# A change to a kernel

A Trainium2 kernel in raw Bass. Each change is traced through the code before it is run; then its result is given, and at the end why.

## The inputs

From the reference program:

~~~python
D_MODEL = 1024
BATCH = 1
SEQ = 512
DEPTH = 2
DEC_BATCH = 1
DEC_SEQ = 1024
PAST_LEN = 128
EPS = 1e-6
N_EVEN = (DEPTH + 1) // 2
N_ODD = DEPTH // 2
W_A = D_MODEL
S5_GROUP = 16
S5_GROUPS = W_A // S5_GROUP
S5_STATE = 64
MLA_HEADS = D_MODEL // 128
MLA_NOPE = 128
MLA_ROPE = 64
MLA_V = 128
W_B = MLA_HEADS * MLA_V
Q_LORA = (3 * D_MODEL) // 8
KV_LORA = D_MODEL // 4
ROPE_THETA = 10000.0
Q_BLOCK = 128
MLA_SCALE = (MLA_NOPE + MLA_ROPE) ** -0.5
W_C = D_MODEL
MLSTM_HEADS = 4
MLSTM_DH = W_C // MLSTM_HEADS
CONV_WIDTH = 3
CONV_PAD = CONV_WIDTH // 2
W_D = D_MODEL
GLA_HEADS = 4
GLA_DK_TOTAL = W_D // 2
GLA_DK = GLA_DK_TOTAL // GLA_HEADS
GLA_DV = W_D // GLA_HEADS
GATE_RANK = 16
GATE_TAU = 16.0
CHUNK = 64
EVEN_SPLITS = (W_A, W_A, Q_LORA, KV_LORA, MLA_ROPE, W_B)
IN_EVEN = sum(EVEN_SPLITS)
ODD_SPLITS = (W_C, W_C, W_C, W_C, 4 * MLSTM_HEADS, GLA_DK_TOTAL, GLA_DK_TOTAL, W_D, W_D, 2 * GATE_RANK)
IN_ODD = sum(ODD_SPLITS)
F32 = jnp.float32
~~~

## The kernel

This version passes the check below. Parts that the changes do not touch are left out, as marked.

~~~python
from contextlib import ExitStack
import math
import numpy as np
import concourse.bass as bass
from concourse import mybir
F32 = mybir.dt.float32
F32R = mybir.dt.float32r
ALU = mybir.AluOpType
ACT = mybir.ActivationFunctionType
AX_X = mybir.AxisListType.X
AX_XY = mybir.AxisListType.XY
P = 128
D = 1024
KT = D // P
LP, LS = 512, 1024
T = LP + LS
# ... lines 17 to 22 left out
QL, KVL, ROPE = 384, 256, 64
CW = QL + KVL + ROPE
HEADS, NOPE, VD = 8, 128, 128
MLA_SCALE = (NOPE + ROPE) ** -0.5
G5, GC, ST = 64, 16, 64
CH = 8
NCS, NCP = LS // CH, LP // CH
IN_ODD = 7216
O_U, O_V, O_O, O_Z, O_G, O_Q, O_K, O_VD, O_ZD, O_LR = 0, 1024, 2048, 3072, 4096, 4112, 4624, 5136, 6160, 7184
MH, MD = 4, 256
# ... lines 33 to 38 left out
class Stage:
# ... lines 40 to 45 left out
    def over(self):
# ... lines 47 to 57 left out
    def sb(self, name, shape, dt=F32):
        return self.ctx.enter_context(self.nc.sbuf_tensor(f"{self.tag}_{name}", shape, dt))
    def ps(self, name, shape):
        return self.ctx.enter_context(self.nc.psum_tensor(f"{self.tag}_{name}", shape, F32))
    def sem(self, name):
        self.sems.append(self.ctx.enter_context(self.nc.semaphore(f"{self.tag}_{name}")))
        return self.sems[-1]
# ... lines 65 to 75 left out
class GluStart:
    CHUNK = (1, 2, 0)
    F0 = 4
    AHEAD = 12
    def __init__(self, nc, d, outer):
# ... lines 81 to 88 left out
        self.raw_in = [outer.sem(f"raw_in{u}") for u in range(4)]
        self.first_in = [outer.sem(f"first_in{k}") for k in range(KT)]
        self.ghi_done, self.glo_done, self.whi_done, self.w_ready, self.grp_done = (
            outer.sem(x) for x in ("ghi_done", "glo_done", "whi_done", "w_ready", "grp_done"))
# ... lines 93 to 106 left out
class AttentionStart:
    KC = 5
    def __init__(self, nc, outer):
# ... lines 110 to 119 stand in the diff
            eng.wait_ge(self.y_out[k], 16 * 6 * D // W256 // 4)
def even_front(nc, d, after):
    NPAIR = G5 // 2
    Q = 2 * NPAIR
    TC = CH * GC
    NC = NCS + NCP
# ... lines 126 to 140 left out
    NG = len(order)
# ... lines 142 to 152 left out
    with Stage(nc, "ef") as s:
# ... lines 154 to 164 left out
        warm = s.sb("warm", [P, 2])
# ... lines 166 to 203 left out
        after.bank = pb
        const_in, s5_in, warm_set, warm_done = (s.sem(x) for x in ("const_in", "s5_in", "warm_set", "warm_done"))
# ... lines 206 to 222 left out
        with s.block() as block:
            @block.sync
            def _(sp):
# ... lines 226 to 260 left out
                def lag_load(b):
# ... lines 262 to 264 left out
                    for t in range(CH):
                        at = (CH - 1 - t) * GC
                        sp.dma_start(wt[t * GC:(t + 1) * GC, :, :],
                                     d["lagrow"][4 * b:4 * b + 4, :, at:at + TC].rearrange("g c n -> c g n")).then_inc(wt_in, 16)
                w_load(0)
                x_load(0)
                sp.dma_start(ident[:, :], d["ident"][:, :]).then_inc(const_in, 16)
                sp.dma_start(gcol[:, :], d["pre_col"][0]).then_inc(const_in, 16)
# ... lines 273 to 305 left out
                for k in range(KT):
                    sp.dma_start(after.wraw[:, k, :], after.w[k, :, :, 0:W256]).then_inc(after.first_in[k], 16)
# ... lines 308 to 314 left out
            def _(pool):
# ... lines 316 to 328 left out
                pool.memset(warm[:, :], 1.0).then_inc(warm_set, 1)
# ... lines 330 to 353 left out
                for k in range(KT):
                    pool.wait_ge(after.whi_done, k + 1)
                    pool.tensor_tensor(grouped(after.wlo[:, k:k + 1, :]), by_group(after.wraw[:, k:k + 1, :]),
                                       grouped(after.whi[:, k:k + 1, :]).bitcast(F32), ALU.subtract).then_inc(after.w_ready, 1)
            @block.scalar
            def _(act):
# ... lines 360 to 396 left out
                def block_diag(b):
# ... lines 398 to 400 left out
                    for h in range(2):
                        r = slice(64 * h, 64 * h + 64)
                        for x, sign in enumerate((1.0, -1.0)):
                            one = bp[r, x, 0, 0, TC - GC:TC]
                            both = bass.AP(one.tensor, one.offset, [one.ap[0], (TC + GC, 2), (TC, 2), (1, GC)])
                            act.activation(bbd[b % 2][r, x, :, :, h * GC:(h + 1) * GC], both, ACT.Copy, scale=sign).then_inc(bbd_done, 1)
# ... lines 407 to 502 left out
            def _(dve):
# ... lines 504 to 645 left out
                def turns(b):
# ... lines 647 to 649 left out
                    for dr in range(2):
                        at = slice(NCP, NC) if dr == 0 else slice(0, NCS)
# ... lines 652 to 748 left out
                for k in range(KT):
                    dve.wait_ge(after.ghi_done, k + 1)
                    tt(after.glo[:, k, :], after.raw[k % 4][:, :], after.ghi[:, k, :].bitcast(F32), ALU.subtract).then_inc(after.glo_done, 1)
            @block.tensor
            def _(pe):
# ... lines 754 to 784 left out
                def lag(b):
# ... lines 786 to 790 left out
                    for x in range(2):
                        for dr in range(2):
                            for j in range(2):
                                at = 64 * dr + 32 * j
# ... lines 795 to 813 left out
                def chunk_out(b):
# ... lines 815 to 819 left out
                    for j in range(2):
# ... lines 821 to 823 left out
                        for x in range(2):
                            for dr in range(2):
                                at = GC * (1 - dr)
# ... lines 827 to 833 left out
                pe.wait_ge(const_in, 32)
# ... lines 835 to 868 left out
                for f in range(after.F0):
                    pe.wait_ge(after.w_ready, f + 1)
                    pe.wait_ge(after.glo_done, f + 1)
                    for h in range(2):
                        after.product(pe, f, h)
def glu(nc, d, start, after):
    NW, NG, KC = D // W256, 6, 5
    TG = NW * NG
    chunk, F0 = start.CHUNK, start.F0
    order = [(0, h, c) for c in chunk for h in range(2)] + [(t, h, c) for t in range(1, NW) for h in range(2) for c in chunk]
    NORM, SQUARE = (8, 12, 18), (3, 7, 13)
    with Stage(nc, "gl") as s:
# ... lines 881 to 884 left out
        cf = [s.sb(f"cf{u}", [P, KC, 512]) for u in range(2)]
# ... lines 886 to 890 left out
        s.sb("gap", [P, 424])
# ... lines 892 to 911 left out
        def cut(c):
            return slice(c * 512, (c + 1) * 512)
        def made(t, h):
            return KT + 2 * (t - 1) + h + 1 if t else KT
        with s.block() as block:
            @block.sync
            def _(sp):
# ... lines 919 to 921 left out
                def latents(i):
                    if i >= 2:
                        sp.wait_ge(cf_out[i % 2], 16)
                    sp.dma_start(cf[i % 2][:, :, :], d["q2"][0:KC * P, cut(chunk[i])].rearrange("(k p) t -> p k t", p=P)).then_inc(cf_in[i % 2], 16)
# ... lines 926 to 943 left out
                for g in range(4, TG):
# ... lines 945 to 949 left out
                    if g - 5 in NORM:
                        i = NORM.index(g - 5)
                        sp.wait_ge(cn_done, KC * (i + 1))
                        sp.dma_start(d["q2"][0:KC * P, cut(chunk[i])].rearrange("(k p) t -> p k t", p=P), cf[i % 2][:, :, :]).then_inc(cf_out[i % 2], 16)
                        if i == 0:
                            latents(2)
                    if g == TG - 2:
                        sp.wait_ge(grp_done, 3 * NG)
                        sp.wait_ge(w_ready, made(2, 1))
                        for u, done in enumerate((after.first_in, after.second_in)):
# ... lines 960 to 966 stand in the diff
                    sp.wait_ge(cf_out[u], 32 - 16 * u)
            @block.gpsimd
# ... lines 969 to 986 left out
            def _(act):
# ... lines 988 to 1001 left out
                def square(i):
# ... lines 1003 to 1005 left out
                    act.activation(sq[:, :, :], cf[i % 2][:, :, :], ACT.Square).then_inc(sq_done, 1)
# ... lines 1007 to 1039 left out
            def _(dve):
# ... lines 1041 to 1045 left out
                def normed(i):
                    a = acc[i % 2]
                    for x, n in enumerate((QL, KVL)):
                        dve.wait_ge(ss_mm, 2 * i + x + 1)
                        dve.tensor_scalar(a[:, cut(x)], a[:, cut(x)], 1.0 / n, EPS, ALU.mult, ALU.add).then_inc(ms_done, 1)
# ... lines 1051 to 1059 left out
                def joined(g):
                    t, h, c = order[g]
                    k = 2 * t + h
                    dve.wait_ge(glo_done, (chunk.index(c) + 1) * KT)
# ... lines 1064 to 1081 left out
            def _(pe):
                def squares(i):
# ... lines 1084 to 1088 left out
                    for x, k in enumerate((0, 3)):
                        pe.matmul(acc[i % 2][:, cut(x)], ones[:, :], sq[:, k, :], start=True, stop=True).then_inc(ss_mm, 1)
# ... lines 1091 to 1122 left out
def attention(nc, d, ahead, start):
    KC = 5
    STEPS = 12 * HEADS
    chunk = (1, 2, 0)
# ... lines 1127 to 1149 left out
    opening = [("k", 0, 1), ("q", 0, 1), ("r", 0, 1), ("k", 0, 2), ("q", 0, 2), ("r", 0, 2)]
# ... lines 1151 to 1164 left out
    roped = {x: i for i, x in enumerate([x for x in opening if x[0] == "r"])}
    with Stage(nc, "at") as s:
        chi, clo = s.sb("chi", [P, KC, T], F32R), s.sb("clo", [P, KC, T], F32R)
# ... lines 1168 to 1170 left out
        assert ahead.bytes <= 4 * (2 * KC * T + 2 * KC * P + 3 * 4 * VD)
        ident = s.sb("ident", [P, P])
        st = [s.sb(f"st{u}", [P, 4]) for u in range(3)]
# ... lines 1174 to 1185 stand in the diff
            rhi, rlo = ([o_.sb(f"{x}{u}", [P, 3, P], F32R) for u in range(2)] for x in ("rhi", "rlo"))
        qrr = s.sb("qrr", [P, T])
        zb, y = ([s.sb(f"{x}{u}", [P, 256]) for u in range(3)] for x in ("zb", "y"))
        pr = [s.sb(f"pr{u}", [P, LS]) for u in range(3)]
        pth, ptl = ([s.sb(f"{x}{u}", [P, LS // P, 2, P], F32R) for u in range(2)] for x in ("pth", "ptl"))
# ... lines 1191 to 1198 stand in the diff
            s.sem(x) for x in ("hw_in", "hhi_done", "hlo_done", "vw_in", "vhi_done", "vlo_done", "rhi_done", "rlo_done"))
        rw_in = [s.sem(f"rw_in{u}") for u in range(2)]
        pj_mm, ph_done, pl_done, rope_mm, sign_set, swap_done, rope_mul, rope_done = (
            s.sem(x) for x in ("pj_mm", "ph_done", "pl_done", "rope_mm", "sign_set", "swap_done", "rope_mul", "rope_done"))
# ... lines 1203 to 1205 left out
            s.sem(x) for x in ("sc_done", "mx_done", "nm_done", "exp_done", "rs_done", "pr_done", "tr_done", "hi_done",
                               "lo_done", "o_done", "y_done"))
# ... lines 1208 to 1215 stand in the diff
        def table(x, c):
            if c == 0:
                return rope[:, x, :].rearrange("p (t n) -> p t n", t=CH)[:, :, 0:NCP]
            return rope[:, x, (c - 1) * 512:c * 512].rearrange("p (t n) -> p t n", t=4)
        def by_position(x, c):
            return x.rearrange("p (t n) -> p t n", t=4 if c else CH)
        def target(x, hi):
# ... lines 1223 to 1225 left out
            return {"q": (qnl, qnh), "k": (knl, knh)}[kind][hi][:, cut(c)]
# ... lines 1227 to 1231 left out
        with s.block() as block:
            @block.sync
            def _(sp):
# ... lines 1235 to 1240 left out
                def value_weights(p):
# ... lines 1242 to 1244 left out
                    for j in range(2):
                        at = (2 * (2 * p + j) + 1) * P
                        sp.dma_start(vraw[:, :, j, :], wkv[:, :, at:at + P]).then_inc(vw_in, 16)
                def rope_weights(p):
# ... lines 1249 to 1258 stand in the diff
                    sp.dma_start(d["qr"][p * P:(p + 1) * P, cut(c)], r1[i % 2][:, :]).then_inc(rope_out[i % 2], 16)
                def query_rope(h):
                    if h:
                        sp.wait_ge(qr_hi, 2 * h)
                        sp.wait_ge(qr_done, 2 * h)
                    for x in range(2):
                        at = h // 2 * P + 64 * x + 32 * (h % 2)
                        for a in range(2):
                            sp.dma_start(qrr[64 * a + 32 * x:64 * a + 32 * x + 32, :], d["qr"][at:at + 32, :]).then_inc(qr_in, 16)
# ... lines 1268 to 1281 left out
                rope_weights(1)
                start.stored(sp, (2, 3))
# ... lines 1284 to 1290 stand in the diff
                rope_weights(2)
                for p in range(4):
                    for c in chunk:
                        rope_store(p, c)
                    if p == 0:
                        for u in range(2):
                            sp.wait_ge(rope_out[u], 16 * (2 - u))
                        sp.wait_ge(over, 1)
                        query_rope(0)
# ... lines 1300 to 1302 left out
                for n in range(STEPS + 6):
                    h, r = divmod(n, 12)
                    if h + 1 < HEADS and r == 2:
                        head_weights(h + 1)
                        query_rope(h + 1)
# ... lines 1308 to 1321 left out
            def _(pool):
# ... lines 1323 to 1332 left out
                def rope_low(p):
                    u = p % 2
                    pool.wait_ge(rhi_done, p + 1)
# ... lines 1336 to 1341 stand in the diff
                    pool.tensor_copy(krh[:, t], kr2[:, 0, t]).then_inc(kr_hi, 1)
                    pool.wait_ge(kr_hi, i + 1)
                    pool.tensor_tensor(krl[:, t], kr2[:, 0, t], krh[:, t].bitcast(F32), ALU.subtract).then_inc(kr_split, 1)
                def query_split(h, long):
                    t = slice(LP, T) if long else slice(0, LP)
# ... lines 1347 to 1353 left out
                head_low(0)
                start.stored(pool, (2, 3))
# ... lines 1356 to 1366 stand in the diff
                        query_split(h, False)
                    if r == 6 and h + 1 < HEADS:
                        head_low(h + 1)
                    if r == 7 and h % 2 == 1 and h + 1 < HEADS:
                        value_low((h + 1) // 2)
                    if r == 8 and h + 1 < HEADS:
                        query_split(h + 1, True)
            @block.scalar
            def _(act):
                def first_high(x, k):
                    act.wait_ge(start.first_in, 16)
                    act.activation(chi[:, k, cut(chunk[0])], cf[0][:, k, :], ACT.Copy).then_inc(chi_done, 1)
                def latent_high(i):
                    act.wait_ge(third_in if i == 2 else start.second_in, 16)
                    act.activation(chi[:, :, cut(chunk[i])], cf[i % 2][:, :, :], ACT.Copy).then_inc(chi_done, 1)
                def head_high(h):
# ... lines 1383 to 1385 left out
                    else:
                        act.wait_ge(start.head_in, 32)
                    act.activation(hhi[:, :, :], (hraw if h else start.hraw)[:, :, :], ACT.Copy).then_inc(hhi_done, 1)
                def value_high(p):
                    act.wait_ge(vw_in, 32 * (p + 1))
                    if p:
# ... lines 1392 to 1398 stand in the diff
                def rope_swap(x):
                    i = roped[x]
                    act.wait_ge(rope_mm, i + 1)
                    if i >= 2:
                        act.wait_ge(rope_done, i - 1)
                    for a in range(2):
                        of, to = slice(64 * (1 - a), 64 * (2 - a)), slice(64 * a, 64 * (a + 1))
                        act.activation(r2[i % 2][to, :], ring[slot[x] % 3][of, :], ACT.Copy, scale=sign[of, :]).then_inc(swap_done, 1)
                def project_high(x):
                    act.wait_ge(pj_mm, made[x])
                    act.wait_ge(*reader(x))
                    act.activation(target(x, True), ring[slot[x] % 3][:, :], ACT.Copy).then_inc(ph_done, 1)
                def exponent(n):
# ... lines 1412 to 1415 left out
                    act.activation(pr[u][:, 0:ln], sc[n % 2][:, 0:ln], ACT.Exp, bias=st[u][:, 1:2],
                                   scale=MLA_SCALE, accum_out=st[u][:, 2:3]).then_inc(exp_done, 1)
                def scaled(n):
                    u, ln = n % 3, tile_of(n)[2][1]
                    act.wait_ge(rs_done, n + 1)
                    act.activation(pr[u][:, 0:ln], pr[u][:, 0:ln], ACT.Copy, scale=st[u][:, 3:4]).then_inc(pr_done, 1)
# ... lines 1422 to 1431 left out
                rope_high(0)
                latent_high(1)
# ... lines 1434 to 1449 stand in the diff
                            rope_high(x[1] + 2)
# ... lines 1451 to 1460 stand in the diff
                        turned_high(n - 2, 0)
                    if 1 <= n < STEPS + 1:
                        scaled(n - 1)
                    if n >= 2 and parts(n - 2) == 2:
# ... lines 1465 to 1470 stand in the diff
                            head_high(h + 1)
                        if r == 6 and h % 2 == 1 and h + 1 < HEADS:
                            value_high((h + 1) // 2)
# ... lines 1474 to 1476 left out
            def _(dve):
                tt = dve.tensor_tensor
                def first_low(x, k):
                    t = cut(chunk[0])
                    dve.wait_ge(chi_done, x + 1)
                    tt(clo[:, k, t], cf[0][:, k, :], chi[:, k, t].bitcast(F32), ALU.subtract).then_inc(clo_done, 1)
                def latent_low(i):
# ... lines 1484 to 1497 stand in the diff
                    u = i % 2
                    if i >= 2:
                        dve.wait_ge(rope_out[u], 16 * (i // 2))
                    dve.wait_ge(swap_done, 2 * i + 2)
                    if i >= 2:
                        dve.wait_ge(rope_done, i - 1)
                    tt(by_position(r1[u][:, :], c), by_position(ring[slot[x] % 3][:, :], c), table(0, c), ALU.mult).then_inc(rope_mul, 1)
                    tt(by_position(r2[u][:, :], c), by_position(r2[u][:, :], c), table(1, c), ALU.mult).then_inc(rope_mul, 1)
                    dve.wait_ge(rope_mul, 2 * i + 2)
                    tt(r1[u][:, :], r1[u][:, :], r2[u][:, :], ALU.add).then_inc(rope_done, 1)
                def project_low(x):
                    dve.wait_ge(ph_done, made[x])
                    dve.wait_ge(*reader(x))
                    tt(target(x, False), ring[slot[x] % 3][:, :], target(x, True).bitcast(F32), ALU.subtract).then_inc(pl_done, 1)
                def peak(n):
                    b, ln = st[n % 3], tile_of(n)[2][1]
# ... lines 1514 to 1516 left out
                    dve.tensor_reduce(b[:, 0:1], sc[n % 2][:, 0:ln], AX_X, ALU.max).then_inc(mx_done, 1)
# ... lines 1518 to 1538 left out
                dve.memset(sign, 1.0).then_inc(sign_set, 1)
                dve.wait_ge(sign_set, 1)
                for a in (0, 96):
# ... lines 1542 to 1561 stand in the diff
                            dve.wait_ge(rope_out[u], 96)
                    if 1 <= n < STEPS + 1:
                        inverse(n - 1)
                    if 2 <= n < STEPS + 2:
# ... lines 1566 to 1571 stand in the diff
                        gated((n - 5) // 2)
                    if n < STEPS:
                        for x in fillers(n):
                            project_low(x)
# ... lines 1576 to 1578 left out
            def _(pe):
# ... lines 1580 to 1596 left out
                def project(x):
# ... lines 1598 to 1607 left out
                    else:
                        pe.wait_ge(hlo_done, h + 1)
                        pe.wait_ge(clo_done, 1 if kind == "k" and c == chunk[0] else chunk.index(c) + 2)
                        ks = range(3) if kind == "q" else range(3, KC)
                        mm = sums(out[:, :], [((hhi[:, k, :], hlo[:, k, :]), (chi[:, k, cut(c)], clo[:, k, cut(c)])) for k in ks])
                    mm.then_inc(pj_mm, 1)
                def rope_group(x):
                    _, p, c = x
                    pe.wait_ge(rlo_done, p + 1)
                    pe.wait_ge(clo_done, chunk.index(c) + 2)
                    free(x)
                    sums(ring[slot[x] % 3][:, :],
                         [((rhi[p % 2][:, k, :], rlo[p % 2][:, k, :]), (chi[:, k, cut(c)], clo[:, k, cut(c)])) for k in range(3)]).then_inc(rope_mm, 1)
                def scores(n, c):
                    h, t, (t0, ln) = tile_of(n)
                    r = n % 12
                    q = slice(t * P, (t + 1) * P)
                    if c == 0:
# ... lines 1626 to 1641 stand in the diff
                    pe.matmul(out, qnl[:, q], knh[:, k], start=False, stop=False)
                    pe.matmul(out, qr[:, q], krh[:, k], start=False, stop=False)
                    mm = pe.matmul(out, qr[:, q], krl[:, k], start=False, stop=True)
# ... lines 1645 to 1653 left out
                def values(m, half):
                    h, t, (t0, ln) = tile_of(2 * m)
                    nb = ln // P
                    if half == 0:
                        pe.wait_ge(lo_done, before(2 * m + 2))
                        if m % 6 == 0:
                            pe.wait_ge(pl_done, made["v", h // 2, 5])
                        elif m % 6 == 4:
# ... lines 1662 to 1674 stand in the diff
                    for g in range(2):
                        if n < STEPS and g < parts(n):
# ... lines 1677 to 1682 stand in the diff
                        for x in fillers(n):
                            project(x)
class FirstPass:
    NT1 = 3
    KO = 2 * D // P
    def __init__(self, nc, outer, tag, w_out, yt, even):
# ... lines 1689 to 1700 left out
                s.sb("gap", [P, 4 * D])
# ... lines 1702 to 1708 left out
        self.raw_in = [outer.sem(f"raw_in{u}") for u in range(3)]
        self.p_in = [outer.sem(f"p_in{u}") for u in range(4)]
        self.whi_done, self.wlo_done, self.phi_done, self.plo_done = (
            outer.sem(x) for x in ("whi_done", "wlo_done", "phi_done", "plo_done"))
        self.loaded, self.made = (2, 1) if even else (5, 2)
        if not even:
            self.y_out = [outer.sem(f"y_out{u}") for u in range(4)]
# ... lines 1716 to 1747 left out
class OddStart:
    NT0 = 4
    def __init__(self, outer):
        self.x_in = [outer.sem(f"x_in{u}") for u in range(4)]
        self.x1_done = [outer.sem(f"x1_done{u}") for u in range(2)]
        self.x1_total = [0, 0]
        (self.sq_done, self.ms_done, self.rt_done, self.rs_done, self.xn_done, self.tp_done, self.hf_done, self.hi_done,
         self.lo_done) = (outer.sem(x) for x in ("sq_done", "ms_done", "rt_done", "rs_done", "xn_done", "tp_done", "hf_done",
                                                 "hi_done", "lo_done"))
        self.w_in, self.whi_done, self.wlo_done, self.grp_done = (
            outer.sem(x) for x in ("w_in", "whi_done", "wlo_done", "grp_done"))
        self.w23_in = {k: outer.sem(f"w{k}_in") for k in (2, 3)}
class CellStart:
    G0 = 5
    CHUNK = (1, 2, 0)
    def __init__(self, nc, outer):
# ... lines 1764 to 1773 left out
            s.sb("gap", [P, 64])
            self.ahi, self.alo = (s.sb(x, [P, 2, T], F32R) for x in ("ahi", "alo"))
        self.w_in, self.wt_mm, self.wth_done, self.wtl_done, self.m_mm, self.mh_done, self.ml_done = (
            outer.sem(x) for x in ("w_in", "wt_mm", "wth_done", "wtl_done", "m_mm", "mh_done", "ml_done"))
        self.ahi_done, self.alo_done, self.grp_done, self.mb_in, self.mask_in = (
            outer.sem(x) for x in ("ahi_done", "alo_done", "grp_done", "mb_in", "mask_in"))
        self.a_in = [outer.sem(f"a_in{i}") for i in range(3)]
# ... lines 1781 to 1799 left out
def out_projection(nc, d, tag, pre, post, segments, even, odd=None):
# ... lines 1801 to 1810 left out
    with Stage(nc, tag) as s:
# ... lines 1812 to 1838 left out
        const_in = s.sem("const_in")
# ... lines 1840 to 1862 left out
        def half(m, b):
            return KO + 2 * (m - NT1) + b
        with s.block() as block:
            @block.sync
            def _(sp):
                def tile(m):
                    for b in range(2):
                        j = half(m, b)
                        if j - 3 < KO:
                            sp.wait_ge(wlo_done, j - 2)
                        else:
                            sp.wait_ge(ylo_done, j - 2 - KO)
                        sp.dma_start(raw[j % 3][:, :].rearrange("p (k t) -> p k t", k=KO // 2),
                                     yt[:, order[b * KT]:order[b * KT] + KT, m * P:(m + 1) * P]).then_inc(raw_in[j % 3], 16)
# ... lines 1877 to 1882 left out
                for i in range(pre.loaded, KO):
# ... lines 1884 to 1887 left out
                    if i == 5:
                        sp.dma_start(gain[:, :], post.partition_broadcast(P)).then_inc(const_in, 16)
# ... lines 1890 to 1993 left out
            def _(dve):
                def scale(i):
                    st = hss[i % 2]
# ... lines 1997 to 2016 left out
                for x, out, m in segs:
                    u = m % 2
                    st = ss[u]
# ... lines 2020 to 2098 left out
def odd_front(nc, d, start, cell):
# ... lines 2100 to 2110 left out
    NG = len(order)
# ... lines 2112 to 2155 left out
    with Stage(nc, "of") as s:
# ... lines 2157 to 2170 left out
        s.sb("gap", [P, 32 + 192])
# ... lines 2172 to 2174 left out
        sb_ = s.sb("sb", [P, NT, GV])
# ... lines 2176 to 2186 left out
        st = [small[:, 108 + 4 * u:112 + 4 * u] for u in range(2)]
# ... lines 2188 to 2218 left out
        const_in, mask_in = s.sem("const_in"), s.sem("mask_in")
# ... lines 2220 to 2972 left out
def mlstm(nc, d, ahead, start):
    NC, CW_ = LS // W256, W256
# ... lines 2975 to 2977 left out
    chunk, G0, NG = start.CHUNK, start.G0, 6
# ... lines 2979 to 3014 left out
    with Stage(nc, "mh") as s:
        qh, ql = (s.sb(x, [P, 2, T], F32R) for x in ("qh", "ql"))
        s.sb("mb0", [P, 2, LS])
        at = s.sb("at", [P, 2, 6, MD])
# ... lines 3019 to 3021 left out
        s.sb("gap", [P, 3 * D - 32])
# ... lines 3023 to 3028 left out
        st = small[:, 384:432].rearrange("p (a n) -> p a n", a=4)
# ... lines 3030 to 3068 left out
        def half(b):
# ... lines 3070 to 3072 left out
        with s.block() as block:
# ... lines 3074 to 3212 left out
            def _(act):
# ... lines 3214 to 3243 left out
                def exps(k):
# ... lines 3245 to 3249 left out
                    cf, cb = cs[:, h, 0, n, 0:1], cs[:, h, 0, n, 1:2]
# ... lines 3251 to 3367 left out
            def _(dve):
# ... lines 3369 to 3437 left out
                def last_scale(i):
                    dve.wait_ge(rt_done, 2 * MH + i)
                    dve.reciprocal(st[:, 3, i:i + 1], st[:, 2, i:i + 1]).then_inc(rs_done, 1)
# ... lines 3441 to 3512 left out
            def _(pe):
# ... lines 3514 to 3601 left out
                def products(g):
# ... lines 3603 to 3615 left out
                    for dr, js in ((0, range(0, i + 1)), (1, range(i, nb))):
                        out = pf[g % 2][:, dr, 0:MD + 2]
                        at_ = (i + 1) * P if dr == 0 else i * P
                        over = sample and 0 <= seg - 1 + dr < NC - 1
# ... lines 3620 to 3679 left out
def even_layer(nc, d):
# ... lines 3681 to 3685 left out
    sems["gx"].over()
    ahead = FirstPass(nc, sems["ex"], "ew", d["e_w_out"], d["yt"], True)
    attention(nc, d, ahead, attention_start)
    sems["ay"].over()
    odd_start = OddStart(sems["ox"])
    even_out_projection(nc, d, ahead, odd_start)
    sems["ex"].over()
    cell_start = CellStart(nc, sems["mx"])
    odd_front(nc, d, odd_start, cell_start)
    sems["ox"].over()
    ahead = FirstPass(nc, sems["oy"], "ow", d["o_w_out"], d["yt"], False)
    mlstm(nc, d, ahead, cell_start)
    sems["mx"].over()
# ... lines 3699 to 3714 left out
SCRATCH = {
    "u_s": (NCS, G5, CH, GC), "u_p": (NCP, G5, CH, GC),
    "za": (D, T), "zb": (D, T), "cq": (T, CW), "gt": (D, T), "yt": (2 * D, T), "x1": (T, D),
    "qn": (HEADS * NOPE, T), "qr": (HEADS * ROPE, T), "kn": (HEADS * NOPE, T), "kr": (P, T), "v": (T, HEADS * VD),
    "uc": (D, T), "tmo": (T, 5 * D), "qkd": (D, T), "at": (D, T), "lagrow": (G5, GC, 15 * GC), "cpow": (8, P, 2 * 2 * 4 * (CH + 1) * GC), "utd": (G5 // 2, P, 2 * (NCS + NCP)),
    "hst": (8, P, 2 * 2 * 4 * (NCS + NCP)), "gg": (P, T), "mrow": (8, T), "q2": (D, T), "k2": (D, T),
}
def constants():
    i = np.arange(P)
    pos = np.concatenate([np.arange(LP), np.arange(LS)]).astype(np.float32)
    inv = (np.float32(10000.0) ** (-np.arange(0, ROPE, 2, dtype=np.float32) / np.float32(ROPE))).astype(np.float32)
    ang = (pos[:, None] * inv[None, :]).astype(np.float64)
    cos, sin = np.cos(ang).astype(np.float32), np.sin(ang).astype(np.float32)
    half = np.concatenate([cos, cos], 1), np.concatenate([-sin, sin], 1)
# ... lines 3729 to 3735 stand in the diff
        "m_from": (i[:, None] >= i[None, :]).astype(np.float32),
    }
def laid_out(a):
    def columns(v):
        return v.reshape(v.shape[0], -1, P).transpose(0, 2, 1)
    def state_major(v):
        v = v[0].reshape(2, G5 // 2, 2, ST, -1)
        return v.transpose(2, 3, 0, 1, 4).reshape(P, 2, G5 // 2, -1)
    uq = a["e_w_uq"][0].reshape(QL, HEADS, NOPE + ROPE)
    rope = uq[:, :, NOPE:]
    return {
        "pre_col": columns(a["pre_norm"]),
        "qn_col": columns(a["e_q_norm"])[0], "kvn_col": columns(a["e_kv_norm"])[0],
        "lam_re": state_major(a["e_lam_re"])[..., 0], "lam_im": state_major(a["e_lam_im"])[..., 0],
        "log_dt": state_major(np.repeat(a["e_log_dt"][..., None], ST, 3))[..., 0],
# ... lines 3751 to 3757 stand in the diff
        "gate2_col": a["o_gate2_b"][0].reshape(2, GH, GK).transpose(1, 2, 0),
    }
def gate_columns(w):
    out = np.zeros((D, P), np.float32)
# ... lines 3762 to 3767 left out
def kernel(**inputs):
# ... lines 3769 to 3772 left out
    for name, shape in INPUTS.items():
        inputs[name] = arrays[name] = np.ascontiguousarray(inputs[name])
# ... lines 3775 to 3789 left out
~~~

## The check

Each version is built for the chip and then run in the instruction-level simulator with its race detector on. The run must end, and the outputs must be finite and agree with the reference within bounds. A version can fail by a data race, a semaphore race, a deadlock, NaN or inf, wrong values, a read of memory that it has not written, or a refusal by the build. The simulator fills memory that was never written with NaN and refuses most reads of bytes that still belong to an earlier tile.

## Change 1, to the kernel above

~~~diff
--- before.py
+++ after.py
@@ -110,10 +110,10 @@
         with Stage(nc, "aw") as s:
             s.sb("ahead", [P, 35 * D + 64])
             self.cf = [s.sb(f"cf{u}", [P, self.KC, 512]) for u in range(2)]
-            self.pos = s.sb("pos", [P, 2, LS])
+            self.rope = s.sb("rope", [P, 2, LS])
             self.hraw = s.sb("hraw", [P, self.KC, P])
-        self.first_in, self.second_in, self.pos_in, self.head_in = (
-            outer.sem(x) for x in ("first_in", "second_in", "pos_in", "head_in"))
+        self.first_in, self.second_in, self.rope_in, self.head_in = (
+            outer.sem(x) for x in ("first_in", "second_in", "rope_in", "head_in"))
         self.y_out = [outer.sem(f"y_out{k}") for k in range(4)]
     def stored(self, eng, ks):
         for k in ks:
@@ -960,7 +960,7 @@
                             sp.wait_ge(cf_out[u], 16)
                             sp.dma_start(after.cf[u][:, :, :], d["q2"][0:KC * P, cut(chunk[u])].rearrange("(k p) t -> p k t", p=P)).then_inc(done, 16)
                         for x in range(2):
-                            sp.dma_start(after.pos[:, x, :], d["rope_fm"][x][:, LP:T]).then_inc(after.pos_in, 16)
+                            sp.dma_start(after.rope[:, x, :], d["rope_fm"][x]).then_inc(after.rope_in, 16)
                         sp.dma_start(after.hraw[:, 0:3, :], d["w_uq_nope"][:, 0:P].rearrange("(k p) n -> p k n", p=P)).then_inc(after.head_in, 16)
                         sp.dma_start(after.hraw[:, 3:5, :], d["e_w_ukv"][:, 0:P].rearrange("(k p) n -> p k n", p=P)).then_inc(after.head_in, 16)
                 for u in range(2):
@@ -1174,12 +1174,13 @@
         qnh, qnl, qr, knh, knl, krh, krl = (s.sb(x, [P, T], F32R) for x in ("qnh", "qnl", "qr", "knh", "knl", "krh", "krl"))
         vh, vl = (s.sb(x, [P, NT, 2, VD], F32R) for x in ("vh", "vl"))
         hraw = s.sb("hraw", [P, KC, P])
-        s.sb("gap", [P, 40])
-        cf, pos, pos_in = start.cf, start.pos, start.pos_in
+        warm = s.sb("warm", [P, 2])
+        s.sb("gap", [P, 32])
+        cf, rope, rope_in = start.cf, start.rope, start.rope_in
         with Stage(nc, "ap") as o_:
             o_.sb("latents", [P, 2, KC, 512])
+            o_.sb("tables", [P, 2, LS])
             kr2 = o_.sb("kr2", [P, 2, T])
-            rope = o_.sb("rope", [P, 2, LS])
             r1 = [o_.sb(f"r1{u}", [P, 512]) for u in range(2)]
             o_.sb("r2", [P, 2 * 512])
             rraw = [o_.sb(f"rraw{u}", [P, 3, P]) for u in range(2)]
@@ -1191,8 +1192,8 @@
         sc = [s.ps(f"sc{u}", [P, LS]) for u in range(2)]
         ring = [s.ps(f"ring{u}", [P, 512]) for u in range(3)]
         o = s.ps("o", [P, 512])
-        r2 = [o[:, :], sc[1][:, 512:1024]]
-        const_in, third_in, rope_set, over = (s.sem(x) for x in ("const_in", "third_in", "rope_set", "over"))
+        r2 = [sc[1][:, 512:1024], o[:, :]]
+        const_in, third_in, over = (s.sem(x) for x in ("const_in", "third_in", "over"))
         kr_in, kr_mul, kr_done, kr_hi, kr_split = (s.sem(x) for x in ("kr_in", "kr_mul", "kr_done", "kr_hi", "kr_split"))
         chi_done, clo_done = s.sem("chi_done"), s.sem("clo_done")
         hw_in, hhi_done, hlo_done, vw_in, vhi_done, vlo_done, rhi_done, rlo_done = (
@@ -1208,8 +1209,8 @@
         z_in = [s.sem(f"z_in{u}") for u in range(3)]
         y_out = [s.sem(f"y_out{u}") for u in range(3)]
         wn = d["w_uq_nope"].rearrange("(k p) n -> p k n", p=P)
-        wr = d["w_uq_rope"].rearrange("(k p) (q a x i) -> q x a p k i", p=P, a=2, x=2, i=32)
-        sign = st[0][:, 0:1]
+        wr = d["w_uq_rope"].rearrange("(k p) (q n) -> q p k n", p=P, n=P)
+        sign = warm[:, 0:1]
         wkv = d["e_w_ukv"].rearrange("(k p) n -> p k n", p=P)
         def cut(c):
             return slice(c * 512, (c + 1) * 512)
@@ -1249,10 +1250,7 @@
                     if p >= 2:
                         sp.wait_ge(rhi_done, p - 1)
                         sp.wait_ge(rlo_done, p - 1)
-                    for x in range(2):
-                        for a in range(2):
-                            at = 64 * x + 32 * a
-                            sp.dma_start(rraw[p % 2][:, :, at:at + 32], wr[p, x, a]).then_inc(rw_in[p % 2], 16)
+                    sp.dma_start(rraw[p % 2][:, :, :], wr[p]).then_inc(rw_in[p % 2], 16)
                 def rope_store(p, c):
                     i = roped["r", p, c]
                     sp.wait_ge(rope_done, i + 1)
@@ -1284,7 +1282,6 @@
                 sp.dma_start(ident[:, :], d["ident"][:, :]).then_inc(const_in, 16)
                 sp.wait_ge(clo_done, 2)
                 sp.dma_start(cf[0][:, :, :], d["q2"][0:KC * P, cut(chunk[2])].rearrange("(k p) t -> p k t", p=P)).then_inc(third_in, 16)
-                sp.wait_ge(rope_set, 2)
                 sp.wait_ge(hlo_done, 1)
                 for a in range(2):
                     sp.dma_start(kr2[64 * a:64 * a + 64, :, :], d["q2"][KC * P:(KC + 1) * P, :].rearrange("(x p) t -> p x t", x=2)).then_inc(kr_in, 16)
@@ -1336,6 +1333,15 @@
                     if p >= 2:
                         pool.wait_ge(rope_mm, 3 * (p - 1))
                     pool.tensor_tensor(rlo[u][:, :, :], rraw[u][:, :, :], rhi[u][:, :, :].bitcast(F32), ALU.subtract).then_inc(rlo_done, 1)
+                def key_rope(i):
+                    c = chunk[i]
+                    t = cut(c)
+                    pool.wait_ge(rope_in, 32)
+                    pool.wait_ge(kr_in, 32)
+                    for x in range(2):
+                        pool.tensor_tensor(by_position(kr2[:, x, t], c), by_position(kr2[:, x, t], c), table(x, c), ALU.mult).then_inc(kr_mul, 1)
+                    pool.wait_ge(kr_mul, 2 * (i + 1))
+                    pool.tensor_tensor(kr2[:, 0, t], kr2[:, 0, t], kr2[:, 1, t], ALU.add).then_inc(kr_done, 1)
                 def key_split(i):
                     t = cut(chunk[i])
                     pool.wait_ge(kr_done, i + 1)
@@ -1356,11 +1362,15 @@
                 rope_low(0)
                 value_low(0)
                 rope_low(1)
-                for i in range(3):
-                    key_split(i)
+                key_rope(0)
+                key_split(0)
+                key_rope(1)
                 rope_low(2)
+                key_split(1)
                 query_split(0, True)
                 rope_low(3)
+                key_rope(2)
+                key_split(2)
                 for n in range(STEPS):
                     h, r = divmod(n, 12)
                     if r == 0:
@@ -1392,7 +1402,7 @@
                         act.wait_ge(pj_mm, made["v", p - 1, 1])
                     act.activation(whv[:, :, :, :], vraw[:, :, :, :], ACT.Copy).then_inc(vhi_done, 1)
                 def rope_high(p):
-                    act.wait_ge(rw_in[p % 2], 64 * (p // 2 + 1))
+                    act.wait_ge(rw_in[p % 2], 16 * (p // 2 + 1))
                     if p >= 2:
                         act.wait_ge(rope_mm, 3 * (p - 1))
                     act.activation(rhi[p % 2][:, :, :], rraw[p % 2][:, :, :], ACT.Copy).then_inc(rhi_done, 1)
@@ -1434,16 +1444,14 @@
                 start.stored(act, (2, 3))
                 for x in opening[0:2]:
                     project_high(x)
-                act.wait_ge(pos_in, 32)
-                for x in range(2):
-                    act.activation(rope[:, x, :].rearrange("p (t n) -> p n t", t=CH), pos[:, x, :].rearrange("p (n t) -> p n t", t=CH), ACT.Copy
-                                   ).then_inc(rope_set, 1)
-                value_high(0)
                 act.wait_ge(sign_set, 3)
                 rope_swap(opening[2])
+                value_high(0)
+                for x in opening[3:5]:
+                    project_high(x)
                 rope_high(1)
                 latent_high(2)
-                for x in opening[3:]:
+                for x in opening[5:-1]:
                     if x[0] == "r":
                         rope_swap(x)
                         if x[1] in (0, 1) and x[2] == 0:
@@ -1451,10 +1459,12 @@
                     else:
                         project_high(x)
                 act.wait_ge(over, 1)
+                act.activation(warm[:, 1:2], sign, ACT.Exp)
                 for n in range(STEPS + 2):
                     h, r = divmod(n, 12)
                     if n == 2:
                         act.wait_ge(over, 2)
+                        act.wait_ge(kr_split, 3)
                         for u in range(2):
                             act.wait_ge(rope_out[u], 96)
                     if n >= 2:
@@ -1465,6 +1475,8 @@
                         turned_high(n - 2, 1)
                     if n < STEPS:
                         exponent(n)
+                        if n == 0:
+                            rope_swap(opening[-1])
                         for x in fillers(n):
                             project_high(x)
                         if r == 5 and h + 1 < HEADS:
@@ -1484,14 +1496,6 @@
                     t = cut(chunk[i])
                     dve.wait_ge(chi_done, i + 2)
                     tt(clo[:, :, t], cf[i % 2][:, :, :], chi[:, :, t].bitcast(F32), ALU.subtract).then_inc(clo_done, 1)
-                def key_rope(i):
-                    c = chunk[i]
-                    t = cut(c)
-                    dve.wait_ge(kr_in, 32)
-                    for x in range(2):
-                        tt(by_position(kr2[:, x, t], c), by_position(kr2[:, x, t], c), table(x, c), ALU.mult).then_inc(kr_mul, 1)
-                    dve.wait_ge(kr_mul, 2 * (i + 1))
-                    tt(kr2[:, 0, t], kr2[:, 0, t], kr2[:, 1, t], ALU.add).then_inc(kr_done, 1)
                 def query_rope(x):
                     _, p, c = x
                     i = roped[x]
@@ -1542,20 +1546,14 @@
                     dve.memset(sign[a:a + 32, :], -1.0).then_inc(sign_set, 1)
                 for x in opening[0:2]:
                     project_low(x)
-                dve.wait_ge(rope_set, 2)
+                dve.wait_ge(rope_in, 32)
                 query_rope(opening[2])
+                for x in opening[3:5]:
+                    project_low(x)
                 latent_low(2)
                 dve.sem_inc(over, 1)
-                for x in opening[3:]:
-                    if x[0] == "r":
-                        query_rope(x)
-                        if x[1] == 0:
-                            for i in ((0,) if x[2] else (1, 2)):
-                                key_rope(i)
-                    else:
-                        project_low(x)
-                dve.wait_ge(rope_done, 12)
-                dve.sem_inc(over, 1)
+                for x in opening[5:-1]:
+                    (query_rope if x[0] == "r" else project_low)(x)
                 for n in range(STEPS + 6):
                     if n == 2:
                         for u in range(2):
@@ -1566,6 +1564,10 @@
                         turned_low(n - 2, 0)
                     if n < STEPS:
                         peak(n)
+                    if n == 0:
+                        query_rope(opening[-1])
+                        dve.wait_ge(rope_done, 12)
+                        dve.sem_inc(over, 1)
                     if 2 <= n < STEPS + 2 and parts(n - 2) == 2:
                         turned_low(n - 2, 1)
                     if n >= 5 and n % 2 == 1 and (n - 5) // 2 < STEPS // 2:
@@ -1626,16 +1628,17 @@
                         if r == 0:
                             pe.wait_ge(pl_done, made["q", h, 1] if h else made["q", 0, 2])
                             pe.wait_ge(qr_done, 2 * h + 1)
-                            pe.wait_ge(kr_split, 3)
+                            pe.wait_ge(kr_split, 2)
                         elif r == 4:
                             pe.wait_ge(pl_done, made["q", h, 2])
                         elif r == 8:
                             pe.wait_ge(pl_done, made["k", h, 0])
                             pe.wait_ge(qr_done, 2 * h + 2)
+                            pe.wait_ge(kr_split, 3)
                         if n >= 2:
                             pe.wait_ge(exp_done, n - 1)
                     elif n == 1:
-                        pe.wait_ge(rope_done, 12)
+                        pe.wait_ge(rope_done, 11)
                     out, k = sc[n % 2][:, cut(c)], slice(t0 + c * 512, t0 + (c + 1) * 512)
                     pe.matmul(out, qnh[:, q], knh[:, k], start=True, stop=False)
                     pe.matmul(out, qnh[:, q], knl[:, k], start=False, stop=False)
@@ -1662,13 +1665,15 @@
                             pe.wait_ge(pl_done, made["v", h // 2, 1])
                         if m:
                             pe.wait_ge(y_done, m)
+                        else:
+                            pe.wait_ge(rope_done, 12)
                     for c in range(half * nb // 2, (half + 1) * nb // 2):
                         for k, (a, b) in enumerate(((vh, pth), (vh, ptl), (vl, pth))):
                             mm = pe.matmul(o[:, 0:256], a[:, t0 // P + c, h % 2, :], b[m % 2][:, c, :, :].rearrange("p a q -> p (a q)"),
                                            start=(c == 0 and k == 0), stop=(c == nb - 1 and k == 2))
                     if half:
                         mm.then_inc(o_done, 1)
-                for x in opening:
+                for x in opening[:-1]:
                     (rope_group if x[0] == "r" else project)(x)
                 pe.wait_ge(const_in, 16)
                 for n in range(STEPS + 6):
@@ -1677,6 +1682,8 @@
                             scores(n, g)
                         if 2 <= n < STEPS + 2 and g < parts(n - 2):
                             turn(n - 2, g)
+                    if n == 0:
+                        rope_group(opening[-1])
                     if n >= 4 and (n - 4) // 2 < STEPS // 2:
                         values((n - 4) // 2, n % 2)
                     if n < STEPS:
@@ -3729,7 +3736,7 @@
     return {
         "ident": np.eye(P, dtype=np.float32),
         "rope_tm": np.concatenate(half, 1),
-        "rope_fm": np.stack([np.tile(h.T, (2, 1)) for h in half]),
+        "rope_fm": np.stack([np.tile(h[LP:].reshape(LS // CH, CH, ROPE).transpose(2, 1, 0).reshape(ROPE, LS), (2, 1)) for h in half]),
         "upto": np.where(i[:, None] <= i[None, :], 0.0, 1e30).astype(np.float32),
         "downto": np.where(i[:, None] >= i[None, :], 0.0, 1e30).astype(np.float32),
         "m_upto": (i[:, None] <= i[None, :]).astype(np.float32),
@@ -3751,7 +3758,7 @@
         "b_re": state_major(a["e_b_re"]), "b_im": state_major(a["e_b_im"]),
         "c_re": state_major(a["e_c_re"].transpose(0, 1, 2, 4, 3)), "c_im": state_major(a["e_c_im"].transpose(0, 1, 2, 4, 3)),
         "d_skip": a["e_d_skip"].reshape(G5, GC).T,
-        "w_uq_nope": uq[:, :, :NOPE].reshape(QL, -1), "w_uq_rope": rope.reshape(QL, -1),
+        "w_uq_nope": uq[:, :, :NOPE].reshape(QL, -1), "w_uq_rope": rope.reshape(QL, HEADS // 2, 2, 2, ROPE // 2).transpose(0, 1, 3, 2, 4).reshape(QL, -1),
         "w_uq_swap": np.concatenate([rope[:, :, ROPE // 2:], rope[:, :, :ROPE // 2]], 2).reshape(QL, -1),
         "conv_col": columns(np.concatenate([a["o_conv_w"][0], a["o_conv_b"]])).transpose(1, 2, 0),
         "gate_w": gate_columns(a["o_w_in"][0]), "gate_b": a["o_gate_b"][0].reshape(2, 2, MH).transpose(0, 2, 1),
~~~

### Trace

1. Hunks in order.
 - `AttentionStart`: `pos`/`pos_in` become `rope`/`rope_in`, same [P, 2, LS].
 - glu sync: loads all of `d["rope_fm"][x]`.
 - attention SBUF: `gap` 40 becomes `warm` [P,2] plus `gap` 32; in stage `ap`, `tables` now precedes `kr2` and the old `rope` is gone.
 - `r2` PSUM halves swapped; `rope_set` removed.
 - `wr` re-viewed; `sign` moves from `st[0]` to `warm`.
 - sync: one rope-weight DMA instead of four; `rope_set` wait dropped before the `kr2` load.
 - pool: gains `key_rope`, and a new order.
 - scalar: count 64 becomes 16, table permutation gone, opening reordered, an `Exp` on `warm`, a `kr_split` wait at n == 2, last swap moved into n = 0.
 - vector: `key_rope` gone, last `query_rope` and second `over` moved into n = 0.
 - tensor: waits `kr_split` 2/3, `rope_done` 11/12, last `rope_group` moved into n = 0.
 - host: `rope_fm` and `w_uq_rope` permuted.

2. Do `start.rope` and `tables` share an address? `aw` starts its buffers after 35·1024+64 floats = 143616 B. In `at`, the assert's terms give 4·(15360+1280+1536) = 72704 for the first buffers; `ident` 512; three `st`; seven T-wide tensors 43008; `vh`,`vl` 24576; `hraw` 2560; old gap 160. With 16-byte `st` packed the sum is 143568; with each padded to 32 it is 143616, exact. So small tensors take 32 B, and `warm` 32 + gap 128 = 160: unchanged. `latents` 0..20480 then `tables` 20480..28672 sit on `cf` and `rope`.

3. Offsets in `ap`: `kr2` 28672..40960, `r1` 40960..45056, dummy `r2` to 49152, `rraw` to 52224, `rhi`/`rlo` to 58368. Total is unchanged. `kr2` overlaps `start.hraw` at 28672..31232. The load follows `sp.wait_ge(hlo_done, 1)`, whose producer is the low split of head 0. It no longer overlaps the tables, so the dropped `rope_set` wait has nothing left to guard. Bytes 32768..40960 were written by scalar after its `stored(act, (2, 3))`; now sync writes them after `stored(sp, (2, 3))`.

4. The later overlay: `qrr` 0..6144, `zb`/`y` to 12288, `pr` 12288..24576, `pth` to 40960, `ptl` to 57344. Thus `pr[2]` (20480..24576) and `pth[0]` cover the tables, `pth` covers `kr2`. At n=0 and 1, `exponent` writes `pr[0]`, `pr[1]`, both in latents, after `over` 1. Could `exponent(2)` or `turned_high(0)` overwrite tables still read by pool or vector? Scalar at n == 2 waits `over` 2 (vector's twelfth rope) and `kr_split` 3 (pool's last read). Both are ahead of those writes. `ptl` is vector's: it waits `rope_out[u]` 96 = six stores each, and `rope_done` 12 already implies the last read of `rhi`/`rlo` by the tensor engine.

5. `sign`: `peak(0)` writes `b[:, 0:1]` of `st[0]` before the moved last `rope_swap`, which would have corrupted the old location. `warm[:, 0:1]` is written by three memsets, each incrementing `sign_set`; scalar waits 3 before reading. `Exp` writes column 1, read by nobody, from finite ±1. Are glu's outgoing stores still reading the bytes of `warm`? The `stored` waits guard regions written by printed `ident` and projection lines; glu's layout and vector's own `stored` call are left out, so this is not settled directly. `ident` at 72704 is guarded by `stored(sp, (2, 3))`, which puts the late buffers near there, far from 143456. No printed line makes a conflict.

6. Values of the tables. New: `h[LP:]` as (128, 8, 64), transposed to (64, 8, 128): column t·128+n holds position 8n+t. The old scalar copy wrote "p (t n)" from "(n t)": the same. Tiled to 128 rows, `rope_fm[x]` is [128, 1024], matching the destination. `INPUTS` is left out; its printed use copies from `inputs[name]`, the caller's arrays, and does not show a fixed shape for this constant. Two loads give 32, the count both readers wait for.

7. Weights: heads 8×64 become (4, a=2, x=2, 32), transposed to (q, x, a, i), column 64x+32a+i. The old DMA placed them at `64 * x + 32 * a`. `wr[p]` is [128, 3, 128] and matches `rraw`. One increment of 16 per load: for p=0,1 the wait is 16; for p=2,3 it is 32, each slot having two loads.

8. Pool `key_rope`: all operands are SBUF fp32, legal on GpSimd. The Trainium skill says consecutive Pool instructions do not synchronise its cores; here each instruction reads the same partitions, and `kr_mul` 2(i+1) and `kr_done` i+1 are waited anyway. `kr_mul` is 2, 4, 6 with only pool incrementing.

9. Deadlock in the opening? Scalar: `rope_swap(r,0,1)` needs `rope_mm` 1, hence `rlo_done` 1. Pool does `rope_low(0)` before `value_low(0)`, and scalar did `rope_high(0)` earlier, so it proceeds. Then `value_high(0)` frees pool; projections k,q of chunk 2 need `clo_done` 3 from `latent_low(1)`, which must be in the omitted lines before the memsets. `rope_high(1)` frees `rope_low(1)`; `latent_high(2)` frees `latent_low(2)`, then `over` 1. Sync's `query_rope(0)` follows `rope_out` for i=0,1,2. Pool's `rope_low(2)` needs `rhi_done` 3, made after the swap of (r,0,0); `rope_low(3)` likewise after (r,1,0). Neither of these waits depends on `key_split(1)`. Closed, given no reverse wait.

10. Is `over` 1 enough for `qrr` over `cf[0]`? Store i=2 follows `rope_done` 3, made by vector after it issued `latent_low(2)`. The Trainium skill gives VectorE a strict FIFO, and the i=2 rope comes later with semaphore waits between.

11. n=0: `scores(0)` needs `kr_split` 2, i.e. chunks 1 and 2, positions 512..1535, exactly the long sequence read for r < 8. Chunk 0 is first read at r == 8, which waits 3. Vector does `peak(0)`, then `query_rope(last)`; scalar does `exponent(0)`, then `rope_swap(last)`; tensor does `scores(0)`, then `rope_group(last)`, before fillers, so ring slot order is kept. Sync's last `rope_store` waits `rope_done` 12 but had already issued `query_rope(0)`, which `scores(0)` needs. No cycle. That `opening[-1]` is the twelfth rope rests on omitted lines; `rope_done` 12 after it and 11 before it agree with that.

12. PSUM: i=11 uses `r2[1]` = `o`; i=10 uses `sc[1][:, 512:1024]`. `scores(1, 1)` waits `rope_done` 11, covering i=10; `scores(1, 0)` is in the other bank. `values(0, 0)`, the tensor engine's first writer of `o`, waits `rope_done` 12. With the old assignment, i=11 in `sc[1]` would have met the wait of 11; the swap removes that. `query_rope` takes one PSUM input per instruction. `i=11` on `r1[1]` waits `rope_out[1]` 80: five earlier stores, i=1..9.

13. Weighing: no fault follows from the printed lines. The riskiest new access is the write of `pr[2]`/`pth[0]` over the live tables and `kr2`, closed by `act.wait_ge(kr_split, 3)` with `over` 2. Next is `o` as rope scratch after `scores(0)`, closed by `pe.wait_ge(rope_done, 12)`. What remains is in omitted lines: the tail of `opening`, the `stored` calls, the shape declarations. The forecast is a pass.

Verdict before the run: it passes the check (chance of passing: 85 in 100).

### Result

The version passed the check.

## Why change 1 passed

A near version failed with a data race:

~~~text
RaceCondition: Single-core race (core 0)
WRITE(at_st0) without proper synchronization with prior op READ(at_st0) which is Activation instruction #608, but this WRITE is only synchronized with Activation instructions through #607.
Prior Instruction I-9286 : ACT Activation wait:S[at_over]>=1 out=[dt.float32@at_warm_set:[[1, 128], [1, 1]]] in=[dt.float32@at_st0_set:[[4, 128], [1, 1]], 0, 1, 0] func=ActivationFunctionType.Exp 
Current Instruction I-10586 : DVE TensorReduce wait:S[at_sc_done]>=1 out=[dt.float32@at_st0_set:[[4, 128], [1, 1]]] in=[dt.float32@at_sc0_set:[[1024, 128], [1, 1024]]] op=AluOpType.max axis=AxisListType.X  update:S[at_mx_done]++1
~~~

From that version to this one:

~~~diff
--- before.py
+++ after.py
@@ -1175,5 +1175,5 @@
         vh, vl = (s.sb(x, [P, NT, 2, VD], F32R) for x in ("vh", "vl"))
         hraw = s.sb("hraw", [P, KC, P])
-        warm = s.sb("warm", [P, 1])
+        warm = s.sb("warm", [P, 2])
         s.sb("gap", [P, 32])
         cf, rope, rope_in = start.cf, start.rope, start.rope_in
@@ -1211,5 +1211,5 @@
         wn = d["w_uq_nope"].rearrange("(k p) n -> p k n", p=P)
         wr = d["w_uq_rope"].rearrange("(k p) (q n) -> q p k n", p=P, n=P)
-        sign = st[0][:, 0:1]
+        sign = warm[:, 0:1]
         wkv = d["e_w_ukv"].rearrange("(k p) n -> p k n", p=P)
         def cut(c):
@@ -1460,5 +1460,5 @@
                         project_high(x)
                 act.wait_ge(over, 1)
-                act.activation(warm[:, :], sign, ACT.Exp)
+                act.activation(warm[:, 1:2], sign, ACT.Exp)
                 for n in range(STEPS + 2):
                     h, r = divmod(n, 12)
~~~

The easiest place to break was the life of `sign`. Before the change, `sign = st[0][:, 0:1]` was safe: the vector engine ran every opening `query_rope`, each behind `dve.wait_ge(swap_done, 2 * i + 2)`, before `peak(0)` rewrote that column, and no `Exp` read it.

The change adds `act.activation(warm[:, 1:2], sign, ACT.Exp)`, which increments nothing, and moves the last `rope_swap` behind `exponent(0)`. `sign = warm[:, 0:1]` keeps both readers safe: only the three memsets write that column, scalar waits `sign_set` 3, and `Exp` writes the other column, the reason for `[P, 2]`.

The near version kept `sign` in `st[0]`. The message names the pair: I-9286, the `Exp` reading `at_st0`, and I-10586, the `TensorReduce` of `peak`, writing the same column after waiting only for `sc_done`. Vector was ordered after Activation #607, not #608. The rule, from the message: a write needs a semaphore path from the completion of another engine's earlier read. In that version the late `rope_swap` would likely also have read the row maximum as its sign; not run.

Other moved accesses are held by `act.wait_ge(kr_split, 3)` with `act.wait_ge(over, 2)`, `pe.wait_ge(rope_done, 11)` on the second half of `sc[1]`, and `pe.wait_ge(rope_done, 12)` before the tensor engine writes `o`.

The trace in hindsight. The forecast was right. Step 5 decided it: `peak(0)` rewrites `st[0][:, 0:1]`, and `warm` takes `sign` out of reach. It used the late `rope_swap` as the victim and did not pair the `Exp` read of `sign` with `peak(0)`, the pair in the near version's message. Steps 2, 4 and 12 close the overlay and PSUM risks; their recounts agree (143616 bytes in step 2, `rope_out[1]` 80 for five stores in step 12).

Step 5 on outgoing stores, step 9 on `latent_low(1)` and step 11 on the twelfth rope rested on left-out lines. For the simulator, the pass settles those doubts and the unseen shape in step 6; the chip was not run.

To carry over. When a change adds a read that increments no semaphore, or moves a read of a constant held in scratch past the next writer of that scratch, check that the writer waits on the increment of a compute instruction or a drain at or after the read, or that the constant has bytes nobody rewrites.
